# A change to a kernel

A Trainium2 kernel in Tile. Each change is traced through the code before it is run; then its result is given, and at the end why.

## The reference

~~~python
import numpy as np
def setup_inputs():
    return {
        "x": np.random.randn(8192, 8192).astype(np.float32),
    }
def reference(x: np.ndarray) -> np.ndarray:
    return np.linalg.norm(x, ord=np.inf, axis=1)
import numpy as _np_drawn
_drawn = setup_inputs
def setup_inputs():
    _np_drawn.random.seed(28297910)
    return _drawn()
~~~

## The kernel

This version passes the check below.

~~~python
from contextlib import ExitStack
import concourse.bass as bass
import concourse.tile as tile
from concourse import bass_utils, mybir
from concourse.masks import make_identity
from concourse._compat import with_exitstack
COOLDOWN = (
    [[4096, 4096]] * 7
    + [[4096, 2048, 2048]]
    + [[2048, 2048, 2048, 2048]]
    + [[2048, 2048, 1536, 1280, 1280]]
)
@with_exitstack
def kernel_body(
    ctx: ExitStack,
    tc: tile.TileContext,
    x: bass.AP,
    out: bass.AP,
):
    nc = tc.nc
    P = 128
    n_rows, n_cols = x.shape
    assert n_rows % P == 0
    T = n_rows // P
    if n_cols == 8192 and T >= len(COOLDOWN):
        chunks = [[n_cols]] * (T - len(COOLDOWN)) + COOLDOWN
    else:
        chunks = [[n_cols]] * T
    x_t = x.rearrange("(t p) m -> t p m", p=P)
    pool = ctx.enter_context(tc.tile_pool(name="sbuf", bufs=5))
    single = ctx.enter_context(tc.tile_pool(name="single", bufs=1))
    psum_pool = ctx.enter_context(tc.tile_pool(name="psum", bufs=1, space=bass.MemoryType.PSUM))
    res = single.tile([P, T], mybir.dt.float32)
    maxch = max(len(c) for c in chunks)
    if maxch > 1:
        partial = single.tile([P, maxch], mybir.dt.float32)
    for t in range(T):
        ch = chunks[t]
        assert sum(ch) == n_cols
        xt = pool.tile([P, n_cols], x.dtype)
        off = 0
        for h, w in enumerate(ch):
            dst = res[:, t : t + 1] if len(ch) == 1 else partial[:, h : h + 1]
            nc.sync.dma_start(
                out=xt[:, off : off + w],
                in_=x_t[t, :, off : off + w],
            )
            nc.vector.tensor_reduce(
                out=dst,
                in_=xt[:, off : off + w],
                axis=mybir.AxisListType.X,
                op=mybir.AluOpType.max,
                apply_absolute_value=True,
            )
            off += w
        if len(ch) > 1:
            nc.vector.tensor_reduce(
                out=res[:, t : t + 1],
                in_=partial[:, : len(ch)],
                axis=mybir.AxisListType.X,
                op=mybir.AluOpType.max,
            )
    ident = single.tile([P, P], mybir.dt.float32)
    make_identity(nc, ident)
    res_t_psum = psum_pool.tile([T, P], mybir.dt.float32)
    nc.tensor.transpose(res_t_psum, res, ident)
    res_t = single.tile([T, P], mybir.dt.float32)
    nc.vector.tensor_copy(out=res_t, in_=res_t_psum)
    nc.sync.dma_start(out=out.rearrange("(t p) -> t p", p=P), in_=res_t)
_INS = ['x']
_OUTS = [((8192,), 'float32')]
def kernel(**inputs):
    import numpy as _np
    import concourse.bacc as _bacc
    import concourse.tile as _tile
    from concourse import mybir as _mybir
    from concourse.bass_utils import run_bass_kernel_spmd as _run
    nc = _bacc.Bacc("TRN2", target_bir_lowering=False, num_devices=1)
    arrays, args = {}, []
    for name in _INS:
        a = _np.ascontiguousarray(inputs[name])
        if a.dtype.kind in "iu":
            a = a.astype(_np.int64)
        arrays[f"in_{name}_dram"] = a
        args.append(nc.dram_tensor(f"in_{name}_dram", a.shape, _mybir.dt.from_np(a.dtype), kind="ExternalInput").ap())
    for i, (shape, dtype) in enumerate(_OUTS):
        dt = _mybir.dt.from_np(_np.dtype(dtype))
        args.append(nc.dram_tensor(f"out_{i}_dram", shape, dt, kind="ExternalOutput").ap())
    with _tile.TileContext(nc) as tc:
        kernel_body(tc, *args)
    r = _run(nc, [arrays], core_ids=[0])
    got = tuple(r.results[0][f"out_{i}_dram"] for i in range(len(_OUTS)))
    return got[0]
~~~

## The check

Each version is built for the chip and then run in the instruction-level simulator with its race detector on. The run must end, and the outputs must be finite and agree with the reference within bounds. A version can fail by a data race, a semaphore race, a deadlock, NaN or inf, wrong values, a read of memory that it has not written, or a refusal by the build. The simulator fills memory that was never written with NaN and refuses most reads of bytes that still belong to an earlier tile. Tile gives a tile its slot at its first write; tiles of one tag take their slots in the order in which the code first writes them, while other ready work may be reordered; a deadlock over slots is found when the kernel is built.

## Change 1, to the kernel above

~~~diff
--- before.py
+++ after.py
@@ -1,15 +1,90 @@
 from contextlib import ExitStack
 import concourse.bass as bass
 import concourse.tile as tile
-from concourse import bass_utils, mybir
+from concourse import mybir
 from concourse.masks import make_identity
 from concourse._compat import with_exitstack
-COOLDOWN = (
-    [[4096, 4096]] * 7
-    + [[4096, 2048, 2048]]
-    + [[2048, 2048, 2048, 2048]]
-    + [[2048, 2048, 1536, 1280, 1280]]
-)
+P = 128
+R = 2
+RING = 3 * 16384
+PAD = 16
+SEMS = 8
+LOAD = (1.1775e-3, 0.075)
+REDUCE = (1.0417e-3, 0.060)
+ROWS = 18
+FIRST = 576
+SNAP = 0.9
+GRAIN = 64
+def tail_loads(n_cols, big):
+    slack = 0.0
+    lag = REDUCE[0] * FIRST + REDUCE[1]
+    loads = []
+    left = ROWS * n_cols
+    while left:
+        room = lag + slack
+        w = FIRST if not loads else 0
+        n = 0
+        while not w or (loads and n):
+            n += 1
+            start = (left - 1) // n_cols * n_cols - (n - 1) * n_cols
+            fit = int((room - REDUCE[1] * n) / REDUCE[0])
+            w = max(w, min(fit, left - start) // GRAIN * GRAIN)
+            if fit <= left - start or start <= 0:
+                break
+        w = max(GRAIN, min(w, big, left))
+        row = (left - w + n_cols - 1) // n_cols * n_cols
+        if loads and left - row >= SNAP * w:
+            w = left - row
+        n = (left - 1) // n_cols - (left - w) // n_cols + 1
+        slack += (LOAD[0] - REDUCE[0]) * w + LOAD[1] - REDUCE[1] * n
+        loads.append(w)
+        left -= w
+    return loads[::-1]
+class Pieces:
+    def __init__(self, tc, ring):
+        self.tc, self.nc, self.ring, self.head = tc, tc.nc, ring, 0
+        self.sems = [tc.alloc_semaphore(f"loaded{i}") for i in range(SEMS)]
+        self.started = self.reduced = 0
+        self.last = []
+    def room(self, w):
+        if self.head + w > RING:
+            self.head = 0
+        at = self.head
+        self.head += w
+        return at
+    def load(self, at, w, src):
+        i = self.started
+        self.started += 1
+        ins = self.nc.sync.dma_start(out=self.ring[:, at : at + w], in_=src)
+        ins.then_inc(self.sems[i % SEMS], 16)
+        self.tc.no_tile_sem_insts.add(ins.ins.name)
+        self.tc.declare_no_dep(ins.ins, group="loads", reason="a reduction stands in between")
+        self.tc.add_to_no_dep_group("loads", ins.ins)
+        if i >= SEMS:
+            self.tc.add_manual_dep(
+                ins.ins,
+                self.last[i - SEMS].name,
+                mybir.DependencyInfo(mybir.DependencyClass.Sync, mybir.DependencyReason.DATA),
+                reason="the semaphore counts one load at a time",
+            )
+    def reduce(self, pairs):
+        i = self.reduced
+        self.reduced += 1
+        for k, (dst, src) in enumerate(pairs):
+            ins = self.nc.vector.tensor_reduce(
+                out=dst,
+                in_=src,
+                axis=mybir.AxisListType.X,
+                op=mybir.AluOpType.max,
+                apply_absolute_value=True,
+            )
+            if k:
+                self.tc.keep_in_program_order(ins)
+            else:
+                ins.wait_op(self.sems[i % SEMS], 16 * (i // SEMS + 1), "sem-ge")
+            self.tc.declare_no_dep(ins.ins, group="loads", reason="waits on the load's semaphore")
+        self.last.append(ins.ins)
+        return ins
 @with_exitstack
 def kernel_body(
     ctx: ExitStack,
@@ -18,55 +93,91 @@
     out: bass.AP,
 ):
     nc = tc.nc
-    P = 128
+    f32 = mybir.dt.float32
     n_rows, n_cols = x.shape
-    assert n_rows % P == 0
-    T = n_rows // P
-    if n_cols == 8192 and T >= len(COOLDOWN):
-        chunks = [[n_cols]] * (T - len(COOLDOWN)) + COOLDOWN
-    else:
-        chunks = [[n_cols]] * T
-    x_t = x.rearrange("(t p) m -> t p m", p=P)
-    pool = ctx.enter_context(tc.tile_pool(name="sbuf", bufs=5))
+    tail = tail_loads(n_cols, R * n_cols)
+    split = n_rows - ROWS * P
+    n_big = split // (R * P)
+    x_big = x[:split].rearrange("(t p r) m -> t p (r m)", p=P, r=R)
+    x_tail = x[split:].rearrange("(p r) m -> p (r m)", p=P)
     single = ctx.enter_context(tc.tile_pool(name="single", bufs=1))
-    psum_pool = ctx.enter_context(tc.tile_pool(name="psum", bufs=1, space=bass.MemoryType.PSUM))
-    res = single.tile([P, T], mybir.dt.float32)
-    maxch = max(len(c) for c in chunks)
-    if maxch > 1:
-        partial = single.tile([P, maxch], mybir.dt.float32)
-    for t in range(T):
-        ch = chunks[t]
-        assert sum(ch) == n_cols
-        xt = pool.tile([P, n_cols], x.dtype)
-        off = 0
-        for h, w in enumerate(ch):
-            dst = res[:, t : t + 1] if len(ch) == 1 else partial[:, h : h + 1]
-            nc.sync.dma_start(
-                out=xt[:, off : off + w],
-                in_=x_t[t, :, off : off + w],
-            )
-            nc.vector.tensor_reduce(
-                out=dst,
-                in_=xt[:, off : off + w],
-                axis=mybir.AxisListType.X,
-                op=mybir.AluOpType.max,
-                apply_absolute_value=True,
-            )
-            off += w
-        if len(ch) > 1:
-            nc.vector.tensor_reduce(
-                out=res[:, t : t + 1],
-                in_=partial[:, : len(ch)],
-                axis=mybir.AxisListType.X,
-                op=mybir.AluOpType.max,
-            )
-    ident = single.tile([P, P], mybir.dt.float32)
+    psum_pool = ctx.enter_context(
+        tc.tile_pool(name="psum", bufs=1, space=bass.MemoryType.PSUM)
+    )
+    ring = single.tile([P, RING + PAD], f32)
+    ident = single.tile([P, P], f32)
+    res_big = single.tile([P, n_big, R], f32)
+    res_tail = single.tile([P, ROWS], f32)
     make_identity(nc, ident)
-    res_t_psum = psum_pool.tile([T, P], mybir.dt.float32)
-    nc.tensor.transpose(res_t_psum, res, ident)
-    res_t = single.tile([T, P], mybir.dt.float32)
-    nc.vector.tensor_copy(out=res_t, in_=res_t_psum)
-    nc.sync.dma_start(out=out.rearrange("(t p) -> t p", p=P), in_=res_t)
+    pieces = Pieces(tc, ring)
+    for t in range(n_big):
+        at = pieces.room(R * n_cols)
+        pieces.load(at, R * n_cols, x_big[t])
+        buf = ring[:, at : at + R * n_cols]
+        pieces.reduce([(res_big[:, t, :], buf.rearrange("p (r m) -> p r m", r=R))])
+    line = single.tile([n_big, P, R], f32)
+    for r in range(R):
+        ps = psum_pool.tile([n_big, P], f32, name=f"ps{r}")
+        nc.tensor.transpose(ps, res_big[:, :, r], ident)
+        nc.scalar.copy(out=line[:, :, r], in_=ps)
+    parts = []
+    col = 0
+    for i, w in enumerate(tail):
+        c = 0
+        while c < w:
+            row = (col + c) // n_cols
+            n = min(w - c, (row + 1) * n_cols - col - c)
+            parts.append((row, i, c, n))
+            c += n
+        col += w
+    of_row = [[q for q in parts if q[0] == row] for row in range(ROWS)]
+    behind = len(of_row[-1]) - 1
+    dst = {}
+    for row, own in enumerate(of_row):
+        if row == ROWS - 1:
+            for k, q in enumerate(own[:-1]):
+                dst[q] = ring[:, RING + k : RING + k + 1]
+            dst[own[-1]] = res_tail[:, row : row + 1]
+        elif len(own) == 1:
+            dst[own[0]] = res_tail[:, row : row + 1]
+        else:
+            some = single.tile([P, len(own)], f32, name=f"parts{row}")
+            for k, q in enumerate(own):
+                dst[q] = some[:, k : k + 1]
+    col = 0
+    for i, w in enumerate(tail):
+        final = i == len(tail) - 1
+        at = RING - w if final else pieces.room(w)
+        pieces.load(at, w, x_tail[:, col : col + w])
+        col += w
+        own = [q for q in parts if q[1] == i]
+        done = pieces.reduce(
+            [
+                (dst[q], ring[:, at + q[2] : at + q[2] + q[3] + (behind if q == parts[-1] else 0)])
+                for q in own
+            ]
+        )
+        for row in range(ROWS - 1):
+            if len(of_row[row]) > 1 and of_row[row][-1][1] == i:
+                best = dst[of_row[row][0]]
+                more = [dst[q] for q in of_row[row][1:]]
+                while more:
+                    two, more = more[:2], more[2:]
+                    to = best if more else res_tail[:, row : row + 1]
+                    nc.gpsimd.tensor_scalar(
+                        out=to,
+                        in0=best,
+                        scalar1=two[0],
+                        scalar2=two[1] if len(two) == 2 else None,
+                        op0=mybir.AluOpType.max,
+                        **(dict(op1=mybir.AluOpType.max) if len(two) == 2 else {}),
+                    )
+    tc.declare_fence(done.ins, group="loads")
+    nc.sync.dma_start(
+        out=out[:split].rearrange("(t q) -> t q", q=P * R),
+        in_=line.rearrange("t p r -> t (p r)"),
+    )
+    nc.sync.dma_start(out=out[split:].rearrange("(p r) -> p r", p=P), in_=res_tail)
 _INS = ['x']
 _OUTS = [((8192,), 'float32')]
 def kernel(**inputs):
~~~

### Trace

1. Hunks in order.
- Imports and constants: `COOLDOWN` goes; `R=2`, `RING=49152`, `PAD=16`, `SEMS=8`, `ROWS=18` arrive.
- `tail_loads`: load widths covering 18·8192 = 147456 columns.
- `Pieces`: ring allocator, eight semaphores `loaded0..7`, loads in no-dep group "loads" and both loads and reductions declared free of it, a Sync edge from load i to the last reduction of load i−8.
- Body: the `bufs=5` pool goes; `ring` [128, 49168], `res_big`, `res_tail`, `line`, `parts{row}` in SBUF; `ps0`, `ps1` in PSUM; GpSimd combines; a fence; two stores.

2. Shapes. `split` = 8192 − 2304 = 5888; `n_big` = 5888/256 = 23 exactly. Row t·256+p·2+r lands in `res_big[p,t,r]`, is transposed to `line[t,p,r]`, and is stored at t·256 + (p·2+r). Tail row split+18p+r lands in `res_tail[p,r]`, stored through "(p r) -> p r". Both maps agree.

3. SBUF bytes per partition. `ring` 196672, `ident` 512, `res_big` 184, `res_tail` 72, `line` 1024, at most 17 small `parts` tiles. With 128 B padding each the total is near 201,000, against about 208 KiB = 212992 usable. More than 5 KiB is spare.

4. Semaphores. Load i does `then_inc(self.sems[i % SEMS], 16)`; its first reduction waits for `16 * (i // SEMS + 1)`. Load 0: `loaded0` ≥ 16; load 8: ≥ 32; load 22: `loaded6` ≥ 48. Can load 8's increments meet reduction 0's wait? The Trainium skill, DMA: Bandwidth & Descriptors, warns that two DMAs in flight on one semaphore allow that. The `add_manual_dep` on `self.last[i - SEMS]` is Sync, so load 8 issues only after reduction 0 has completed. One load per semaphore is in flight. Later pairs (k>0) carry `keep_in_program_order` behind the waiting one on the FIFO Vector queue.

5. Ring reuse, big loop. `room(16384)` gives 0, 16384, 32768, then wraps; t=22 takes 16384 and leaves head = 32768. Load 3 overwrites slot 0, and the manual edge does not reach it (i < 8). `declare_no_dep(..., group="loads")` is declared for loads and reductions, and only loads are added with `add_to_no_dep_group`. So load-after-load and reduction-after-load edges are dropped; reductions are not members, so load 3's edge to reader reduction 0 is not among those the lines drop. The bodies of these helpers are not printed; the reason string "a reduction stands in between" matches this reading.

6. `tail_loads` by hand, last load first. lag = 0.660.
- 576; slack = 0.0782+0.015 = 0.0932; left 146880.
- room 0.753, fit 665 → 640; slack 0.1951.
- room 0.855, fit 763 → 704; slack 0.3057.
- fit 869 → 832; slack 0.4337.
- fit 992 → 960; slack 0.5791.
- fit 1131 → 1088; slack 0.7418.
- fit 1288 → 1280; slack 0.9306. Sum 6080, 2112 left in row 17.
- fit 1469 → 1408; slack 1.1368; 704 left in row 17.
- fit 1667 > 704, so n=2: fit 1609 → 1600. left − w = 138368, row = 139264, left − row = 704 < 1440, no snap. It holds 896 of row 16 and 704 of row 17.

Row 17 has 9 parts, `behind` = 8. The eight partials occupy `ring[:, RING : RING+8]`, inside `PAD` = 16. The final reduction reads `at` = 48576 to 49160: 576 data columns and exactly those eight. They are written by earlier reductions and read with `apply_absolute_value=True`, harmless on non-negative values. These are not loads, so Tile's edges are not declared away.

7. Continuing backward, to place the final load. Slack after 1600: 1.3091.
- 1792 (fit 1832), slack 1.5675; 2048 (fit 2080), 1.8606; 2304 (fit 2362), 2.1885; row 16 has 1152 left.
- n=2 fit 2619 → 2560, 2.4911; row 15 left 6784.
- 2944, 2.9059; 3328, 3.3729; left 512.
- n=2 fit 3756 → 3712, 3.8320; row 14 left 4992.
- 4224, 4.4206; left 768.
- n=2 fit 4762 → 4736, 5.0187; row 13 left 4224.
- n=2 fit 5336 → 5312, 5.6951; row 12 left 7104.
- 6016, 6.5271; left 1088.
- n=2 fit 6784.2 → 6784, 7.4033; row 11 left 2496.
- fit 7625 → 7616, 8.3926; row 10 left 3072.
- fit 8575 → 8512, 9.5035; row 9 left 2752.
- fit 9641 → 9600, 10.7622; row 8 left 1344.
- n=2 fit 10849 > 9536, n=3 fit 10792 → 10752, 12.1173; row 6 left 6976.
- n=2 fit 12150 → 12096 (6976 < 10886, no snap), 13.7149; row 5 left 3072.
- n=3 fit 13626 → 13568, 15.4525; row 3 left 5888.
- n=3 fit 15294 → 15232, 17.4160; row 1 left 7040, left = 15232.
- n=2: start = 0, w = 15232, done.

That is 9 + 20 = 29 tail loads.

8. Ring positions forward from head 32768. 15232 at 32768 (end 48000); wrap: 15232, 13568, 12096 end at 40896; 10752 wraps: 10752, 9600, 8512, 7616, 6784 end at 43264; 6016 would reach 49280 > 49152, wraps. Then 6016, 5312, 4736, 4224, 3712, 3328, 2944, 2560, 2304, 2048, 1792, 1600, 1408, 1280, 1088, 960, 832, 704, 640 sum to 47488, no wrap. Does the final load at 48576..49152 overwrite unread data? No tail load reached past 48000; the last writer there is big load t=20, reduced long before, and the edge to `last[i-8]` alone already covers it on the FIFO queue. The 640 load ends at 47488, clear of it.

9. Partly overlapping loads. A new load covers pieces of several older loads, e.g. the 10752 load at 0 over the 15232 load at 0. Each older load's columns are all read by its reductions (`parts` tiles every column of `w`), so each write-after-write has a reading reduction between, which waited on that load's semaphore or is kept behind the one that did.

10. GpSimd combines. `in0=best`, pointer scalars from `parts{row}`, all SBUF fp32, no PSUM. Row 16 has five parts (1152, 2304, 2048, 1792, 896): first `best` in place with two scalars, then `res_tail[:,16]` with two. Two-part rows use one scalar and no `op1`. Each core stays on its own partitions. The combine is traced after the reduction of the row's last load. Row 0 lies wholly in tail load 0 and writes `res_tail` directly; row 17 is written by the final reduction. All 18 columns have a writer.

11. PSUM. `ps0`, `ps1` are separate tags, [23,128] fp32, 512 B, one bank each. The strided operand `res_big[:, :, r]` steps 2 elements inside the partition; `nc.scalar.copy` reads PSUM into strided `line`. Both stores read Tile-tracked tiles after their writers.

12. Weighing. Indices, padding, space and semaphore counts hold, and no printed line gives a certain fault. The riskiest new access is a load overwriting ring bytes still being reduced; it is closed by `add_to_no_dep_group("loads", ins.ins)` appearing only in `load`, which leaves the load-after-reduction edge in place. Remaining risk is a race report on the hand-made waits or a build refusal. The forecast is a pass.

Verdict before the run: it passes the check (chance of passing: 77 in 100).

### Result

The version passed the check. It also gave the right result on a Trainium2 chip.

## Why change 1 passed

A near version read memory that it had not written, or went out of bounds:

~~~text
RuntimeError: Attempt to read data for sbuf tensor ring_61 (id: 6) accessed memory that's uninitialized
~~~

From that version to this one:

~~~diff
--- before.py
+++ after.py
@@ -79,5 +79,7 @@
                 apply_absolute_value=True,
             )
-            if k == 0:
+            if k:
+                self.tc.keep_in_program_order(ins)
+            else:
                 ins.wait_op(self.sems[i % SEMS], 16 * (i // SEMS + 1), "sem-ge")
             self.tc.declare_no_dep(ins.ins, group="loads", reason="waits on the load's semaphore")
~~~

`reduce` declares every reduction free of the "loads" group, so Tile draws no edge from a load to its reader. The only tie is `wait_op`, and only the first reduction of a load (k = 0) carries it. A tail load that spans a row boundary has later reductions: tail load 0 is 16384 wide and holds rows 0 and 1, so it has two.

In the near version, `if k == 0:` left those later reductions with neither a wait nor an edge. Tile may reorder ready work, so one of them likely issued at the start of the run. The message says "uninitialized" for `ring_61`. Big loads 0 to 2 fill columns 0 to 49152, so such a read of load data came before they landed. The message names no instruction.

`self.tc.keep_in_program_order(ins)` holds each later reduction behind the waiting one. The Trainium skill, PSUM — Partial Sum Buffer, states that the VectorE queue is strict FIFO, so it cannot start before the wait is met. The deciding rule comes from the code and that page: each reader of a load that Tile does not track needs to be ordered after the load, and the wait itself or a fixed place behind it on the same engine's queue does that. The helper's body is not printed; its effect is read from the two runs.

The trace in hindsight. Step 4 decided it with `keep_in_program_order`; step 12 ranked another access riskiest.

Step 7: "15294 → 15232" missed the snap (14080 ≥ 13708.8): w = 14080, and the last width computed is 16384. The count stays 29.
Step 8: "end 48000" is 49152; "end at 40896" is 39744; "No tail load reached past 48000" and "big load t=20" are false: tail load 0 last wrote 48576..49152. Its reductions come 28 loads earlier, so the conclusion holds.
Step 9: "15232 load at 0" is 14080.

Steps 4 and 5 rested on unprinted helper bodies. The run settles the race-report and build doubts.

To carry over. When a change removes Tile's load-to-reader edges and adds a hand-written semaphore wait, list every reader of each load and check that it is ordered after the load, for instance because it carries the wait or is pinned on the same engine behind the instruction that does.
